# A change to a kernel

A Trainium2 kernel in Tile. Each change is traced through the code before it is run; then its result is given, and at the end why.

## The inputs

From the reference program:

~~~python
D_MODEL = 1024
BATCH = 1
SEQ = 512
DEPTH = 1
NSA_HEADS = 8
NSA_KV_GROUPS = 2
HEAD_DIM = 64
Q_PER_KV = NSA_HEADS // NSA_KV_GROUPS
NSA_WIDTH = NSA_HEADS * HEAD_DIM
KV_WIDTH = NSA_KV_GROUPS * HEAD_DIM
CMP_BLOCK = 32
CMP_STRIDE = 16
CMP_HIDDEN = 256
SLC_BLOCK = 64
SLC_TOPK = 16
SLC_QBLOCK = 64
WINDOW = 512
WIN_BLOCK = 128
FORCE_BONUS = 1000.0
SSM_GROUP = 16
SSM_GROUPS = 32
SSM_STATE = 64
SSM_WIDTH = SSM_GROUPS * SSM_GROUP
D_FF = 2816
RMS_EPS = 1e-6
IN_WIDTH = NSA_WIDTH + 6 * KV_WIDTH + 3 * NSA_HEADS + SSM_WIDTH + 2 * D_MODEL
kernel_name = "nsa_s5_gated_macaron_layer"
~~~

The reference program's inputs, by name, type and shape:

~~~text
x: float32 [1, 512, 1024]
ffn1_norm: float32 [1, 1024]
ffn1_w_gate: float32 [1, 1024, 2816]
ffn1_w_up: float32 [1, 1024, 2816]
ffn1_w_down: float32 [1, 2816, 1024]
mix_norm: float32 [1, 1024]
w_in: float32 [1, 1024, 3864]
q_norm: float32 [1, 64]
k_norm_cmp: float32 [1, 64]
k_norm_slc: float32 [1, 64]
k_norm_win: float32 [1, 64]
cmp_pos_k: float32 [1, 32, 64]
cmp_pos_v: float32 [1, 32, 64]
cmp_k_w1: float32 [1, 2048, 256]
cmp_k_w2: float32 [1, 256, 64]
cmp_v_w1: float32 [1, 2048, 256]
cmp_v_w2: float32 [1, 256, 64]
w_nsa_proj: float32 [1, 512, 1024]
ssm_lambda_re: float32 [1, 32, 64]
ssm_lambda_im: float32 [1, 32, 64]
ssm_log_step: float32 [1, 32]
ssm_b_re: float32 [1, 32, 64, 16]
ssm_b_im: float32 [1, 32, 64, 16]
ssm_c_re: float32 [1, 32, 16, 64]
ssm_c_im: float32 [1, 32, 16, 64]
ssm_d: float32 [1, 32, 16]
ssm_glu_w: float32 [1, 512, 2048]
w_out: float32 [1, 1024, 1024]
ffn2_norm: float32 [1, 1024]
ffn2_w_gate: float32 [1, 1024, 2816]
ffn2_w_up: float32 [1, 1024, 2816]
ffn2_w_down: float32 [1, 2816, 1024]
~~~

## The kernel

This version passes the check below. Parts that the changes do not touch are left out, as marked.

~~~python
import math
from contextlib import ExitStack
import numpy as np
import concourse.bass as bass
import concourse.tile as tile
from concourse import mybir
from concourse.masks import make_identity
F32 = mybir.dt.float32
F32R = mybir.dt.float32r
BF16 = mybir.dt.bfloat16
I32 = mybir.dt.int32
AF = mybir.ActivationFunctionType
ALU = mybir.AluOpType
AX = mybir.AxisListType
D = 1024
T = 512
FF = 2816
KD = D // 128
KF = FF // 128
HEADS = 8
NEG = -1e30
EPS = 1e-6
SLAB_W = {"blk": 1024, "tokk": 1024, "tokv": 840, "cmpk": 1024, "cmpv": 1024, "prod": 0, "pair": 4096}
PRI = 2000
NRAW = 5
NW = 3
SPRI = 0
LAG = 2
PVLAG = 3
PADA, PADB, PADC, PADD = 4, 0, 0, 4
EX = (0, 2, 3, 4, 7)
NH = 58
PUMP = (4, 2, 3)
STEP = (1, 3, 2, 3, 4, 3, 4, 2)
WIDE = ("ffn1",)
WARM = 9
CUT = ((0, 256), (256, 512), (512, 1024))
MAGIC = 12582912.0
FF1_CHUNKS = [(0, 6), (6, 12), (12, 17), (17, 22)]
HEAD = 4
PAIR_CHUNKS = [2, 2, 2, 3]
LEAD = "D1"
SEQ = ["2D65D7N43", "26D57N43"] + ["26D57ND43"] * 4 + ["26D57N43", "26D57N43", "26D57D43"]
def fast_steps():
    ends = [HEAD]
    for n in PAIR_CHUNKS:
        ends.append(ends[-1] + 2 * n)
    down = []
    for c, e in enumerate(ends):
        b = ends[c - 1] if c else 0
        down.append([[(c, d, f) for f in (g, g + 1) for d in range(h, h + 4)]
                     for h in range(0, KD, 4) for g in range(b, e, 2)])
    steps = [("plain", f) for f in range(HEAD)]
    queue = down.pop(0)
    left = list(PAIR_CHUNKS)
    for i, seq in enumerate([LEAD] + SEQ):
        for ch in seq:
            if ch == "D":
                steps.append(("down", queue.pop(0)))
            else:
                steps.append(("prod", i if ch == "N" else max(i - 1, 0), "P1" if ch == "N" else "P" + ch))
        if i:
            left[0] -= 1
# ... lines 64 to 68 left out
def fast_plan(p):
    out = []
    for st in fast_steps()[0]:
        if st[0] == "plain":
            f = st[1]
            out += [("blk", [(f"{p}_w_{nm}", k * 128, f * 128) for k in range(KD)]) for nm in ("gate", "up")]
        elif st[0] == "down":
            out.append(("blk", [(f"{p}_w_down", f * 128, d * 128) for _, d, f in st[1]]))
        else:
            out.append(("pair" if st[2] == "P1" else "prod", (p,) + st[1:]))
    return out
O_Q, O_KC, O_VC, O_KS, O_VS, O_KW, O_VW, O_NG, O_U, O_GN, O_GS = (
    0, 512, 640, 768, 896, 1024, 1152, 1280, 1304, 1816, 2840)
def ffn_down_order(c0, c1):
    order = [(d, f) for d in (0, 1) for f in range(c0, c1 - 1)]
    order += [(0, c1 - 1), (1, c1 - 1)]
    order += [(d, f) for d in range(2, KD) for f in range(c0, c1)]
    return order
def ffn_groups(p, c0, c1):
    head = [[0, 1]] if c0 == 0 and p in WIDE else []
    return head + [[f] for f in range(c0 + 2 * len(head), c1)]
def gu_order(fs):
    if len(fs) > 1:
        return [(f, nm, k) for k in range(KD) for f in fs for nm in ("gate", "up")]
    return [(f, nm, k) for f in fs for nm in ("gate", "up") for k in range(KD)]
def ffn_blocks(p, chunks):
    out = []
    for c0, c1 in chunks:
        for fs in ffn_groups(p, c0, c1):
            out += [(f"{p}_w_{nm}", k * 128, f * 128) for f, nm, k in gu_order(fs)]
        out += [(f"{p}_w_down", f * 128, d * 128) for d, f in ffn_down_order(c0, c1)]
    return out
def proj(col):
    return [("w_in", k * 128, col) for k in range(KD)]
def stream_plan():
    plan = []
    def blks(lst):
        assert len(lst) % 8 == 0
        for i in range(0, len(lst), 8):
            plan.append(("blk", lst[i:i + 8]))
    blks(ffn_blocks("ffn1", FF1_CHUNKS))
    cols = {"u": O_U, "kc": O_KC, "vc": O_VC, "q": O_Q, "gs": O_GS, "gn": O_GN}
    for kind in M1_ORDER + FILL:
        if kind[0] in cols:
            blks(proj(cols[kind[0]] + 128 * kind[1]))
        elif kind[0] == "gl":
            m = kind[1]
            blks([("ssm_glu_w", k * 128, D + m * 128) for k in range(4)]
                 + [("ssm_glu_w", k * 128, m * 128) for k in range(4)])
        elif kind[0] in SLAB_W:
            plan.append(kind)
    for m in range(0, KD, 2):
        if m > 2:
            blks(proj(O_GN + 128 * m))
            blks(proj(O_GN + 128 * (m + 1)))
        blks([("w_nsa_proj", k * 128, (m + a) * 128) for a in range(2) for k in range(4)])
    for m in range(KD):
        blks([("w_out", k * 128, m * 128) for k in range(KD)])
    return plan + fast_plan("ffn2")
SM = {}
_o = 0
for _n, _w in (("g1", 8), ("gm", 8), ("g2", 8), ("qn", 1), ("knc", 1), ("kns", 1), ("knw", 1),
               ("posk", 16), ("posv", 16), ("w2k", 256), ("w2v", 128),
               ("lr", 16), ("li", 16), ("ls", 16), ("dd", 16),
               ("br", 256), ("bi", 256), ("cr", 256), ("ci", 256)):
    SM[_n] = (_o, _o + _w)
    _o += _w
SM_W = _o
M1_ORDER = [("u", 0), ("u", 1), ("u", 2), ("u", 3), ("kc", 0), ("tokk", 0), ("S", 0), ("tokk", 1),
            ("cmpk", 0), ("cmpk", 1), ("vc", 0), ("S", 1), ("tokv", 0), ("tokv", 1), ("S", 2), ("cmpk", 2),
            ("tokv", 2), ("q", 0), ("Y", 1), ("kt", 0), ("cmpv", 0), ("cmpk", 3), ("Y", 0), ("cmpv", 1),
            ("q", 1), ("S", 3), ("cmpv", 2), ("ck", 0), ("q", 2), ("Y", 2), ("cmpv", 3), ("cv", 0),
            ("ck", 1), ("q", 3), ("Y", 3)]
FILL = [("gs", 2), ("gs", 1), ("gs", 0), ("gl", 1), ("gs", 3), ("gl", 0), ("gs", 5), ("gl", 2), ("gs", 4),
        ("gl", 4), ("gl", 5), ("gl", 3), ("gs", 6), ("gl", 6), ("gs", 7), ("gn", 3), ("gn", 2), ("gn", 1),
        ("gl", 7), ("gn", 0)]
class Stream:
    def __init__(self, tc, nc, pool, dram, plan):
        self.nc, self.pool, self.dram, self.plan, self.tc = nc, pool, dram, plan, tc
        self.off = []
        o = 0
        for kind, _ in plan:
            self.off.append(o)
            o += SLAB_W[kind] * 128
        self.raw, self.hi, self.lo = {}, {}, {}
        self.pairs, self.big = {}, None
        self.nload = self.nsplit = 0
        self.cur = -1
        self.pos = 8
    def load(self, upto, first=None):
        while self.nload <= min(upto, len(self.plan) - 1):
            i = self.nload
            if self.plan[i][0] in ("prod", "pair"):
                self.nload += 1
                continue
            w = SLAB_W[self.plan[i][0]]
            t = self.pool.tile([128, 1024], F32, name="wraw", tag="wraw", bufs=NRAW)
# ... lines 166 to 171 left out
    def cuts(self, i, w):
        return [slice(a, b) for a, b in CUT] if i == 0 else [slice(0, w)]
    def split(self, upto, between=None):
        nc = self.nc
        while self.nsplit <= min(upto, len(self.plan) - 1):
# ... lines 177 to 180 left out
            if kind in ("prod", "pair"):
                hi = self.pool.tile([128, 1024], F32R, name="whi", tag="whi", bufs=NW)
                lo = self.pool.tile([128, 1024], F32R, name="wlo", tag="wlo", bufs=NW)
# ... lines 184 to 187 left out
            elif kind not in ("cmpk", "cmpv"):
                hi = self.pool.tile([128, 1024], F32R, name="whi", tag="whi", bufs=NW)
                lo = self.pool.tile([128, 1024], F32R, name="wlo", tag="wlo", bufs=NW)
# ... lines 191 to 200 left out
        at = [j for j, e in enumerate(self.plan) if e[0] == "pair" and e[1][:2] == (p, i)]
        if not at or (p, i) in self.pairs:
# ... lines 203 to 213 left out
    def operand(self, p, i, nm):
# ... lines 215 to 218 left out
        if nm == "P6":
            add(a11, a11, a21)
        elif nm == "P7":
            add(a12, a12, a11)
            add(a11, a11, a22, ALU.subtract)
        elif nm == "P3":
            del self.pairs[p, i]
        return {"P1": a11, "P2": a12, "P6": a11, "P5": a21, "P7": a11, "P4": a22, "P3": a12}[nm]
    def slab(self, kind):
        for s in (self.cur,):
            self.hi.pop(s, None)
            self.lo.pop(s, None)
            self.raw.pop(s, None)
        self.cur += 1
        s = self.cur
        assert self.plan[s][0] == kind, (self.plan[s][0], kind)
        with self.tc.high_priority(offset=SPRI if s else 0):
            self.split(s + NW - 1)
        self.load(s + NRAW)
        return self.hi.get(s), self.lo.get(s), self.raw.get(s)
    def blk(self):
        if self.pos == 8:
            self.hl = self.slab("blk")
            self.pos = 0
        c = slice(self.pos * 128, (self.pos + 1) * 128)
        self.pos += 1
        return self.hl[0][:, c], self.hl[1][:, c]
def build(ctx, tc, xT_in, wstream, small_in, out):
    nc = tc.nc
    DU, DQ, DX = nc.sync, nc.sync, nc.sync
    V, S, G, PE = nc.vector, nc.scalar, nc.gpsimd, nc.tensor
    ctx.enter_context(tc.manual_schedule(engines={mybir.EngineType.PE}))
    cp = ctx.enter_context(tc.tile_pool(name="const", bufs=1))
    wp = ctx.enter_context(tc.tile_pool(name="wts", bufs=1))
    hp = ctx.enter_context(tc.tile_pool(name="heap", bufs=1))
    pp = ctx.enter_context(tc.tile_pool(name="psum", bufs=1, space=bass.MemoryType.PSUM))
    dp = ctx.enter_context(tc.tile_pool(name="dram", bufs=1, space=bass.MemoryType.DRAM))
    def H(name, dt=F32):
        return hp.tile([128, 512], dt, name=name, tag="h", bufs=NH)
    def B8(name, dt=F32):
        return hp.tile([128, 2048], dt, name=name, tag="b", bufs=4)
    def PS(name="ps"):
        return pp.tile([128, 512], F32, name=name, tag="ps", bufs=8)
# ... lines 262 to 266 left out
    sm = cp.tile([128, SM_W], F32, name="sm")
# ... lines 268 to 276 left out
    def smc(n, a=0, b=None):
        s, e = SM[n]
        return sm[:, s + a:(s + b if b is not None else e)]
    ident = cp.tile([128, 128], F32, name="ident")
    make_identity(nc, ident)
    ones = cp.tile([128, 128], F32, name="ones")
    G.memset(ones, 1.0)
    bd2 = cp.tile([128, 2], F32, name="bd2")
# ... lines 285 to 287 left out
    causal = cp.tile([128, 512], F32, name="causal")
# ... lines 289 to 291 left out
    cneg = cp.tile([128, 4, 32], F32, name="cneg")
# ... lines 293 to 295 left out
    c01 = cp.tile([128, 4, 32], F32, name="c01")
# ... lines 297 to 299 left out
    def rsqrt(src, scale, n, name, eps=EPS):
        w = cp.tile([128, 4, n], F32, name=name)
        x, y, u, v = (w[:, i, :] for i in range(4))
        V.tensor_scalar(x, src, scale, eps, op0=ALU.mult, op1=ALU.add)
        V.tensor_scalar(y.bitcast(I32), x.bitcast(I32), -0.5, 1597463007.0, op0=ALU.mult, op1=ALU.add)
        for _ in range(3):
            V.scalar_tensor_tensor(u, y, -0.5, x, op0=ALU.mult, op1=ALU.mult)
            V.tensor_tensor(v, u, y, op=ALU.mult)
            V.scalar_tensor_tensor(y, v, 1.5, y, op0=ALU.add, op1=ALU.mult)
        return y
    def mm3(ps, w, xh, xl, start, stop):
        hi, lo = w
        PE.matmul(ps, hi, xh, start=start, stop=False)
        PE.matmul(ps, lo, xh, start=False, stop=False)
        PE.matmul(ps, hi, xl, start=False, stop=stop)
    def feed(d, x, gain, xgh, xgl):
        h, l = H("xgh", F32R), H("xgl", F32R)
        S.activation(h, x, AF.Copy, scale=gain)
        V.scalar_tensor_tensor(l, x, gain, h, op0=ALU.mult, op1=ALU.subtract)
        xgh[d], xgl[d] = h, l
    class Norm:
        def __init__(self, nm):
            self.nm, self.acc = nm, None
        def add(self, x):
            if self.acc is None:
                self.acc = H("nacc")
                S.activation(self.acc, x, AF.Square)
            else:
                sq = H("nsq")
                S.activation(sq, x, AF.Square)
                (V if self.nm == "1" else G).tensor_tensor(self.acc, self.acc, sq, op=ALU.add)
        def a(self):
            ps = PS("nps")
            for t in range(4):
                PE.matmul(ps[:, t:t + 1], self.acc[:, t * 128:(t + 1) * 128], ones[:, 0:1],
                          start=True, stop=True)
            self.r = rsqrt(ps[:, 0:4], 1.0 / D, 4, f"nr_{self.nm}")
            self.acc = None
            dg = H("ndg")
            V.tensor_tensor(dg.rearrange("p (a b) -> p a b", a=4),
                            ident[:, None, :].to_broadcast([128, 4, 128]),
                            self.r[:, :, None].to_broadcast([128, 4, 128]), op=ALU.mult)
            self.dg = dg
        def b(self):
            ps = PS("nps2")
            PE.matmul(ps, ones, self.dg, start=True, stop=True)
            R = H("R")
            S.activation(R, ps, AF.Copy)
            self.dg = None
            self.R = R
    def ffn(p, chunks, xgh, xgl, norm, xT, nxt, tick, tock, wide=False):
        held = []
        def finish(f, pair, act):
            g = H("g")
            V.tensor_tensor(g, pair["gate"], norm.R, op=ALU.mult)
            th = H("th")
            S.activation(th, g, AF.Tanh, scale=0.5)
            u = H("u")
            V.tensor_tensor(u, pair["up"], norm.R, op=ALU.mult)
            V.scalar_tensor_tensor(g, th, 1.0, g, op0=ALU.add, op1=ALU.mult)
            V.tensor_tensor(u, g, u, op=ALU.mult)
            if wide and f < 8:
                if f % 4 == 0:
                    wt[0] = B8("ahb", F32R), B8("alb", F32R)
                ah, al = (x[:, (f % 4) * 512:(f % 4) * 512 + 512] for x in wt[0])
            else:
                ah, al = H("ah", F32R), H("al", F32R)
            S.activation(ah, u, AF.Copy)
# ... lines 368 to 370 left out
        for ci, (c0, c1) in enumerate(chunks):
            act = {}
            for fs in ffn_groups(p, c0, c1):
                pairs = {f: {nm: PS("gu") for nm in ("gate", "up")} for f in fs}
                for i, (f, nm, k) in enumerate(gu_order(fs)):
                    mm3(pairs[f][nm], ws.blk(), xgh[k], xgl[k], k == 0, k == KD - 1)
                    if i == KD - 1 and held:
                        norm.b()
                        while held:
                            finish(*held.pop(0))
                if fs[0] == 0:
                    norm.a()
                    held = [(f, pairs[f], act) for f in fs]
                else:
                    for f in fs:
                        finish(f, pairs[f], act)
                for f in fs:
                    tick()
                pairs = None
            last = ci == len(chunks) - 1
            if last:
                for k in range(KD):
# ... lines 393 to 396 left out
            for d, f in ffn_down_order(c0, c1):
# ... lines 398 to 401 left out
                if left[d] == 0:
                    ps = pss.pop(d)
                    if last:
                        nxt(d, ps)
                    else:
                        V.scalar_tensor_tensor(xT[d], ps, 0.25, xT[d], op0=ALU.mult, op1=ALU.add)
                    tock(ci)
    def fast_ffn(p, gname, x, norm, xgh, xgl, home, nxt):
        steps, ends = fast_steps()
        X = {}
# ... lines 412 to 416 left out
        def cut(q, k, nms):
            h, l = H("xqh", F32R), H("xql", F32R)
            S.activation(h, q, AF.Copy)
            V.tensor_tensor(l, q, h, op=ALU.subtract)
            for nm, c in zip(nms, (a, b)):
                X[nm, k] = h[:, c], l[:, c]
        def side1():
            for k in range(4):
                for j in (k, k + 4):
                    xn[j] = H("xn")
                    V.scalar_tensor_tensor(xn[j], x[j], smc(gname, j, j + 1), norm.R, op0=ALU.mult, op1=ALU.mult)
                    x[j] = None
                hl = H("xqhl", F32R)
                S.activation(hl[:, a], xn[k][:, a], AF.Copy)
                V.tensor_tensor(hl[:, b], xn[k][:, a], hl[:, a], op=ALU.subtract)
                X["P1", k] = hl[:, a], hl[:, b]
                cut(xn[k + 4], k, ("P2", "P3"))
        def side2():
            for k in range(4):
                q = tt[k] = H("xt")
                V.tensor_tensor(q[:, a], xn[k][:, a], xn[k][:, b], op=ALU.subtract)
                V.scalar_tensor_tensor(q[:, b], q[:, a], -1.0, xn[k + 4][:, b], op0=ALU.mult, op1=ALU.subtract)
                cut(q, k, ("P5", "P6"))
        def side3():
            for k in range(4):
                q = H("xt")
                V.tensor_tensor(q[:, a], xn[k + 4][:, b], xn[k][:, b], op=ALU.subtract)
                V.scalar_tensor_tensor(q[:, b], tt.pop(k)[:, b], -1.0, xn[k + 4][:, a],
                                       op0=ALU.mult, op1=ALU.subtract)
                xn[k] = xn[k + 4] = None
                cut(q, k, ("P7", "P4"))
        def parts(f, u):
            ah, al = H("ah", F32R), H("al", F32R)
            S.activation(ah, u, AF.Copy)
            V.tensor_tensor(al, u, ah, op=ALU.subtract)
            act[f] = (ah, al)
        def plain_end(f, ps):
            g = H("g")
            V.tensor_tensor(g, ps["gate"], norm.R, op=ALU.mult)
            th = H("th")
            S.activation(th, g, AF.Tanh, scale=0.5)
            u = H("u")
            V.tensor_tensor(u, ps["up"], norm.R, op=ALU.mult)
            V.scalar_tensor_tensor(g, th, 1.0, g, op0=ALU.add, op1=ALU.mult)
            V.tensor_tensor(u, g, u, op=ALU.mult)
            parts(f, u)
        def quarter(f, half, c):
            if f not in ut:
                ut[f] = H("u")
            th = H("th")
            S.activation(th[:, 0:256], c[:, 0:256], AF.Tanh, scale=0.5)
            V.scalar_tensor_tensor(th[:, 0:256], th[:, 0:256], 1.0, c[:, 0:256], op0=ALU.add, op1=ALU.mult)
            V.tensor_tensor(ut[f][:, 256 * half:256 * half + 256], th[:, 0:256], c[:, 256:512], op=ALU.mult)
        def product(i, nm):
# ... lines 471 to 474 left out
            ps = bank[i, bk]
            hi, lo, _ = ws.slab("pair" if nm == "P1" else "prod")
            last = nm in ("P4", "P2", "P3")
            n = 0
# ... lines 479 to 492 left out
            if nm == "P2":
# ... lines 494 to 496 left out
                quarter(f0, 0, c)
            elif nm == "P7":
                c = H("mc")
                V.scalar_tensor_tensor(c, bank[i, "C"], -1.0, cq.pop((i, "P7")), op0=ALU.mult, op1=ALU.subtract)
# ... lines 501 to 534 left out
        held = None
# ... lines 536 to 569 left out
    s5d = {(nme, t): dp.tile([128, 512], F32, name=f"s5{nme}{t}") for nme in ("vr", "vi", "er", "ei") for t in range(4)}
    def s5_fetch(t):
        for nme in ("vr", "vi", "er", "ei"):
            x = H(nme)
            nc.sync.dma_start(x, s5d[nme, t])
            s5[nme][t] = x
# ... lines 576 to 578 left out
        V.tensor_scalar(n, r, 1.4426950408889634, MAGIC, op0=ALU.mult, op1=ALU.add)
        yield
        V.tensor_scalar(n, n, MAGIC, None, op0=ALU.subtract)
# ... lines 582 to 589 left out
        V.scalar_tensor_tensor(p, p, 1.0, r, op0=ALU.add, op1=ALU.mult)
        V.tensor_scalar(p, p, 1.0, None, op0=ALU.add)
        yield
        V.tensor_scalar(q, n, 0.5, -0.25, op0=ALU.mult, op1=ALU.add)
        V.tensor_scalar(q, q, MAGIC, None, op0=ALU.add)
        V.tensor_scalar(q, q, MAGIC, None, op0=ALU.subtract)
        yield
        V.tensor_tensor(n, n, q, op=ALU.subtract)
# ... lines 598 to 602 left out
    def floor2(o, x):
        V.tensor_scalar(o, x, 0.5, -0.25, op0=ALU.mult, op1=ALU.add)
        V.tensor_scalar(o, o, MAGIC, None, op0=ALU.add)
        V.tensor_scalar(o, o, MAGIC, None, op0=ALU.subtract)
    def s5_prep():
        A = H("s5a")
# ... lines 609 to 612 left out
        V.tensor_tensor(a[2], lr, step, op=ALU.mult)
# ... lines 614 to 623 left out
        V.tensor_scalar(n, n, MAGIC, None, op0=ALU.subtract)
# ... lines 625 to 633 left out
        V.tensor_tensor(z, r, r, op=ALU.mult)
# ... lines 635 to 638 left out
        V.scalar_tensor_tensor(s, p, 1.0, r, op0=ALU.add, op1=ALU.mult)
# ... lines 640 to 643 left out
        V.tensor_scalar(c, p, 1.0, None, op0=ALU.add)
# ... lines 645 to 653 left out
        V.tensor_tensor(e1, o, c, op=ALU.mult)
        V.tensor_tensor(e2, n, s, op=ALU.mult)
        V.tensor_tensor(e1, e1, e2, op=ALU.add)
        V.tensor_tensor(sinw, e1, z, op=ALU.mult)
        yield
        V.tensor_tensor(e1, n, c, op=ALU.mult)
        V.tensor_tensor(e2, o, s, op=ALU.mult)
        V.tensor_tensor(e1, e1, e2, op=ALU.subtract)
        V.tensor_tensor(cosw, e1, z, op=ALU.mult)
# ... lines 663 to 667 left out
        def cmul(orr, oi, xr, xi, yr, yi):
            V.tensor_tensor(a[4], xr, yr, op=ALU.mult)
            V.tensor_tensor(a[5], xi, yi, op=ALU.mult)
            V.tensor_tensor(orr, a[4], a[5], op=ALU.subtract)
            V.tensor_tensor(a[4], xr, yi, op=ALU.mult)
            V.tensor_tensor(a[5], xi, yr, op=ALU.mult)
            V.tensor_tensor(oi, a[4], a[5], op=ALU.add)
# ... lines 675 to 679 left out
        rho = cp.tile([128, 16], F32, name="rho")
        V.tensor_tensor(a[4], mag, mag, op=ALU.mult)
        V.tensor_tensor(rho, a[4], a[4], op=ALU.mult)
# ... lines 683 to 685 left out
        V.tensor_scalar(am, pr[1], 1.0, None, op0=ALU.subtract)
        V.tensor_tensor(a[4], lr, lr, op=ALU.mult)
        V.tensor_tensor(a[5], li, li, op=ALU.mult)
        V.tensor_tensor(den, a[4], a[5], op=ALU.add)
        V.reciprocal(den, den)
        yield
        V.tensor_tensor(a[4], am, lr, op=ALU.mult)
        V.tensor_tensor(a[5], pi[1], li, op=ALU.mult)
        V.tensor_tensor(a[4], a[4], a[5], op=ALU.add)
        V.tensor_tensor(kr, a[4], den, op=ALU.mult)
        yield
        V.tensor_tensor(a[4], pi[1], lr, op=ALU.mult)
        V.tensor_tensor(a[5], am, li, op=ALU.mult)
        V.tensor_tensor(a[4], a[4], a[5], op=ALU.subtract)
        V.tensor_tensor(ki, a[4], den, op=ALU.mult)
# ... lines 701 to 704 left out
        W = [B8("wre"), B8("wim")]
# ... lines 706 to 708 left out
        t1, t2 = H("s5t1"), H("s5t2")
# ... lines 710 to 744 left out
        for hf in range(2):
# ... lines 746 to 764 left out
            for T4 in (2 * hf, 2 * hf + 1):
                X = [H("xr"), H("xi")]
# ... lines 767 to 832 left out
    def pump(n):
        with tc.high_priority(offset=-PRI):
            for _ in range(n):
                next(gen, None)
# ... lines 837 to 844 left out
    with tc.manual_schedule(engines={mybir.EngineType.Activation, mybir.EngineType.DVE}):
# ... lines 846 to 857 left out
        gk = cp.tile([128, 3], F32, name="gk")
# ... lines 859 to 862 left out
    spill = dp.tile([KD, 128, 512], F32, name="xspill")
    def after1(d, ps):
        x = xT[d]
        V.scalar_tensor_tensor(x, ps, 0.25, x, op0=ALU.mult, op1=ALU.add)
        feed(d, x, smc("gm", d, d + 1), xmh, xml)
        nm.add(x)
        DX.dma_start(spill[d], x)
        xT[d] = None
    ffn("ffn1", FF1_CHUNKS, xgh, xgl, n1, xT, after1, lambda: pump(PUMP[0]),
        lambda ci: pump(PUMP[1 if ci == 0 else 2]))
    for _ in gen:
        pass
    def gelu2(ps, n):
        y, w = H("ge1"), H("ge2")
        S.activation(y[:, :n], ps, AF.Square)
        V.tensor_scalar(w[:, :n], y[:, :n], 0.044715, 1.0, op0=ALU.mult, op1=ALU.add)
        V.tensor_tensor(w[:, :n], ps, w[:, :n], op=ALU.mult)
        S.activation(y[:, :n], w[:, :n], AF.Tanh, scale=math.sqrt(2.0 / math.pi))
        V.scalar_tensor_tensor(y[:, :n], y[:, :n], 1.0, ps, op0=ALU.add, op1=ALU.mult)
        return y[:, :n]
    Sst = {}
    ud = [dp.tile([128, 512], F32, name=f"ud{t}") for t in range(4)]
    gd = [[dp.tile([128, 512], F32, name=f"gd{t}{x}") for x in range(2)] for t in range(4)]
    Up = [None] * 4
    def mm_proj(ps):
        for k in range(KD):
            mm3(ps, ws.blk(), xmh[k], xml[k], k == 0, k == KD - 1)
    def u_evac(t, ps):
        u = H("u5")
        V.tensor_tensor(u.rearrange("p (a j) -> p j a", a=4), ps.rearrange("p (j a) -> p j a", a=4),
                        nm.R.rearrange("p (j a) -> p j a", a=4), op=ALU.mult)
        DU.dma_start(ud[t], u)
        up = H("up")
        src = ud[t].rearrange("(q c) (a j) -> a c q j", q=4, a=4)
        for a_ in range(4):
            DU.dma_start(up[32 * a_:32 * a_ + 32].rearrange("p (q j) -> p q j", q=4), src[a_])
        Up[t] = up
    upend = []
    s5_fetch(0)
    for t in range(4):
        ps = PS("pu")
        mm_proj(ps)
        upend.append(ps)
        if t == 0:
# ... lines 907 to 914 left out
    R = nm.R
    r = nm.r
    rx = cp.tile([128, 3, 4], F32, name="rx")
    V.tensor_tensor(rx[:, 0], r, r, op=ALU.mult)
    V.tensor_scalar(rx[:, 1], r, 0.5, None, op0=ALU.mult)
    def cmp_evac(ps):
        e = H("kce")
        ev = e.rearrange("p (g s) -> p g s", g=2)
        pv = ps.rearrange("p (s a) -> p a s", a=2)
        rv = R.rearrange("p (s a) -> p a s", a=2)
        for g in range(2):
            h = slice(64 * g, 64 * g + 64)
            for a_ in range(2):
                V.tensor_tensor(ev[64 * a_:64 * a_ + 64, g, :], pv[h, a_, :], rv[h, a_, :], op=ALU.mult)
        return e
    def cmp_blocks(e, pos):
        bq = []
        ev = e.rearrange("p (g s q) -> p q g s", g=2, q=8)
        for hf in range(2):
            b = H("bq")
            G.tensor_tensor(b[:, :496].rearrange("p (q g i) -> p q g i", q=8, g=2),
                            ev[:, :, :, hf:hf + 31],
                            smc(pos, 8 * hf, 8 * hf + 8)[:, :, None, None].to_broadcast([128, 8, 2, 31]),
                            op=ALU.add)
            bq.append(b)
        return bq
    blkc = {}
    def cmp_proj(nme):
        ps = PS("pc")
        mm_proj(ps)
        blkc[nme] = cmp_blocks(cmp_evac(ps), {"kc": "posk", "vc": "posv"}[nme])
    def s5_state(t):
# ... lines 947 to 959 left out
        V.tensor_tensor(m[0], pv[0], er, op=ALU.mult)
        V.tensor_tensor(m[1], pv[1], ei, op=ALU.mult)
        V.tensor_tensor(m[2], pv[0], ei, op=ALU.mult)
        V.tensor_tensor(m[3], pv[1], er, op=ALU.mult)
# ... lines 964 to 974 left out
        V.tensor_tensor(p0, sr, er, op=ALU.mult)
        V.tensor_tensor(p1, si, ei, op=ALU.mult)
        V.tensor_tensor(p2, si, er, op=ALU.mult)
        V.tensor_tensor(p3, sr, ei, op=ALU.mult)
# ... lines 979 to 987 left out
    def s5_out(t):
        ps = PS("s5y")
# ... lines 990 to 997 left out
        g = gelu2(ps, 512)
        gh, gl = H("gh", F32R), H("gl", F32R)
        S.activation(gh, g, AF.Copy)
        V.tensor_tensor(gl, g, gh, op=ALU.subtract)
        for x, (tl, lst) in enumerate(((gh, gT[0]), (gl, gT[1]))):
            DU.dma_start(gd[t][x], tl.bitcast(F32))
            o = H("gT", F32R)
# ... lines 1005 to 1023 left out
    def tok_k_end():
        kraw = [H("kraw0"), H("kraw1")]
        ksum = cp.tile([128, 4, 4], F32, name="ksum")
# ... lines 1027 to 1048 left out
    gate = cp.tile([128, 4, 24], F32, name="gate")
    def tok_v(s_):
        if s_ == 0:
            st_["pv"] = [PS("pv") for _ in range(4)]
        pvt = st_["pv"]
        hi, lo, _ = ws.slab("tokv")
        for kk in range(3 if s_ < 2 else 2):
            k = 3 * s_ + kk
            c = slice(kk * 280, (kk + 1) * 280)
# ... lines 1058 to 1062 left out
    def tok_v_end():
        pvt = st_.pop("pv")
        for t in range(4):
            for b in range(2):
                v4 = V2[b][t // 2].rearrange("p (t g c) -> p t g c", t=2, g=2)[:, t % 2]
                src = pvt[t][:, b * 128:(b + 1) * 128].rearrange("p (g d) -> p g d", g=2)
                S.activation(v4[:, :, 0:64], src, AF.Copy, scale=r[:, t:t + 1])
                V.scalar_tensor_tensor(v4[:, :, 64:128], src, r[:, t:t + 1], v4[:, :, 0:64],
                                       op0=ALU.mult, op1=ALU.subtract)
            S.activation(gate[:, t, :], pvt[t][:, 256:280], AF.Tanh, scale=rx[:, 1, t:t + 1])
        V.tensor_scalar(gate, gate, 0.5, 0.5, op0=ALU.mult, op1=ALU.add)
    K2 = []
    def k_turn():
        kd = st_.pop("kd")
        for i in range(4):
            ps = PS("kt")
            for t in range(4):
                PE.transpose(ps[:, t * 128:(t + 1) * 128], kd[t][:, i * 128:(i + 1) * 128], ident)
            k2, tmp = H("k2", F32R), H("k2t", F32R)
            gcol = gk[:, i // 2:i // 2 + 1]
            S.activation(k2[0:64], ps[0:64], AF.Copy, scale=gcol[0:64])
            S.activation(tmp[64:128], ps[64:128], AF.Copy, scale=gcol[64:128])
            V.scalar_tensor_tensor(k2[64:128], ps[64:128], gcol[64:128], tmp[64:128],
                                   op0=ALU.mult, op1=ALU.subtract)
            K2.append(k2)
    VC = H("VC", F32R)
# ... lines 1089 to 1102 left out
    def cmp_k_end():
        hk = st_.pop("cmpk")
        ps = PS("kc")
        for hf in range(2):
            PE.matmul(ps[:, 0:62], smc("w2k", hf * 128, hf * 128 + 128), hk[:, hf * 62:hf * 62 + 62],
                      start=hf == 0, stop=hf == 1)
        kcs = H("kcs")
        S.activation(kcs[:, 0:62], ps[:, 0:62], AF.Square)
        st_["kc"] = ps, kcs
    def cmp_k_norm():
        ps, kcs = st_.pop("kc")
# ... lines 1114 to 1121 left out
        tv = tmp[:, 0:62].rearrange("p (g i) -> p g i", g=2)
        S.activation(k2v[0:64], kv3[0:64], AF.Copy, scale=gk[0:64, 2:3])
        S.activation(tv[64:128], kv3[64:128], AF.Copy, scale=gk[64:128, 2:3])
        V.scalar_tensor_tensor(k2v[64:128], kv3[64:128], gk[64:128, 2:3], tv[64:128],
                               op0=ALU.mult, op1=ALU.subtract)
# ... lines 1127 to 1130 left out
    def cmp_v_mid():
        hv = st_.pop("cmpv")
        hrep = H("hrep")
        V.memset(hrep, 0.0)
        hrv = hrep.rearrange("p (f g r i) -> p f g r i", f=2, g=2, r=4)
        for hf in range(2):
            V.tensor_copy(hrv[:, hf, :, :, 0:31],
                          hv[:, hf * 62:hf * 62 + 62].rearrange("p (g i) -> p g i", g=2)[:, :, None, :]
                          .to_broadcast([128, 2, 4, 31]))
        st_["hrep"] = hrep
    def cmp_v_end():
        hrep = st_.pop("hrep")
        ps = PS("vc")
        for g in range(2):
            for hf in range(2):
                PE.matmul(ps[:, g * 64:g * 64 + 64], hrep[:, hf * 256 + g * 128:hf * 256 + g * 128 + 128],
                          smc("w2v", hf * 64, hf * 64 + 64), start=hf == 0, stop=hf == 1)
        vcv = VC[:, 0:256].rearrange("p (g c) -> p g c", g=2)
        psv = ps[:, 0:128].rearrange("p (g d) -> p g d", g=2)
        S.activation(vcv[:, :, 0:64], psv, AF.Copy, scale=0.5)
        V.scalar_tensor_tensor(vcv[:, :, 64:128], psv, 0.5, vcv[:, :, 0:64], op0=ALU.mult, op1=ALU.subtract)
    Qh, Ql = [None] * HEADS, [None] * HEADS
    qsq = {}
    def q_tile(t):
        ps = PS("pq")
        mm_proj(ps)
        qsq[t] = H("qsq")
        S.activation(qsq[t], ps, AF.Square)
        for e in range(2):
            hd = 2 * t + e
            a_, b = slice(64 * e, 64 * e + 64), slice(64 - 64 * e, 128 - 64 * e)
            Qh[hd], Ql[hd] = H("qh", F32R), H("ql", F32R)
            S.activation(Qh[hd][a_], ps[a_], AF.Copy)
            V.tensor_tensor(Ql[hd][a_], ps[a_], Qh[hd][a_], op=ALU.subtract)
            for x in (Qh[hd], Ql[hd]):
                DQ.dma_start(x[b].bitcast(F32), x[a_].bitcast(F32))
    qs = cp.tile([128, 4, 8], F32, name="qs")
    def q_scale():
        pq2 = st_.pop("pq2")
        V.tensor_tensor(qs, pq2[:, 0:32].rearrange("p (a b) -> p a b", a=4),
                        rx[:, 0, :, None].to_broadcast([128, 4, 8]), op=ALU.mult)
        qy = rsqrt(qs.rearrange("p a b -> p (a b)"), 1.0 / 64, 32, "qn_")
        V.scalar_tensor_tensor(qs, qy.rearrange("p (a b) -> p a b", a=4), 0.125,
                               r[:, :, None].to_broadcast([128, 4, 8]), op0=ALU.mult, op1=ALU.mult)
    def q_sums(t):
        if t == 0:
            st_["pq2"] = PS("pq2")
        sq = qsq.pop(t)
        for tt in range(4):
            PE.matmul(st_["pq2"][:, tt * 8 + 2 * t:tt * 8 + 2 * t + 2], sq[:, tt * 128:(tt + 1) * 128], bd2,
                      start=True, stop=True)
    for kind, i in M1_ORDER[4:]:
        if kind in ("kc", "vc"):
            cmp_proj(kind)
        elif kind == "S":
            s5_state(i)
        elif kind == "Y":
            s5_out(i)
        elif kind == "tokk":
            tok_k(i)
            if i == 1:
                tok_k_end()
        elif kind == "tokv":
            tok_v(i)
            if i == 2:
                tok_v_end()
        elif kind == "kt":
            k_turn()
        elif kind in ("cmpk", "cmpv"):
            cmp_hidden(kind, i, blkc["kc" if kind == "cmpk" else "vc"])
            if i == 3:
                del blkc["kc" if kind == "cmpk" else "vc"]
        elif kind == "q":
            q_tile(i)
            if i:
                q_sums(i - 1)
        elif kind == "ck":
            (cmp_k_end, cmp_k_norm)[i]()
        elif kind == "cv":
            cmp_v_mid()
    s5.clear()
    ms = [None] * KD
    tg, tn = {}, {}
    def filler():
        for kind, m in FILL:
            if kind == "gl":
                pv, pg = PS("fv"), PS("fg")
                for ps in (pg, pv):
                    for k in range(4):
                        mm3(ps, ws.blk(), gT[0][k], gT[1][k], k == 0, k == 3)
                        yield
                t1 = H("ft1")
                S.activation(t1, pg, AF.Tanh, scale=0.25)
                a_ = H("fa")
                V.scalar_tensor_tensor(a_.rearrange("p (j a) -> p a j", a=4),
                                       t1.rearrange("p (a j) -> p a j", a=4), 1.0,
                                       pv.rearrange("p (a j) -> p a j", a=4), op0=ALU.add, op1=ALU.mult)
                V.scalar_tensor_tensor(a_, tg.pop(m), 1.0, a_, op0=ALU.add, op1=ALU.mult)
                ms[m] = a_
            else:
                px = PS("fx")
                for k in range(KD):
                    mm3(px, ws.blk(), xmh[k], xml[k], k == 0, k == KD - 1)
                    yield
                t1 = H("fs")
                V.tensor_tensor(t1, px, R, op=ALU.mult)
                S.activation(t1, t1, AF.Tanh, scale=0.5)
                (tg if kind == "gs" else tn)[m] = t1
    fill = filler()
    def pad(n):
        for _ in range(n):
            next(fill, None)
    PTc = [None, None]
    csc = {}
    def c_scores(g):
        ps = PS("cs")
        for hh in range(4):
            PE.matmul(ps, k2z[g][:, hh * 128:hh * 128 + 128], Qh[4 * g + hh], start=hh == 0, stop=False)
            PE.matmul(ps, k2z[g][:, hh * 128:hh * 128 + 128], Ql[4 * g + hh], start=False, stop=hh == 3)
        sc = H("csc")
        S.activation(sc, ps, AF.Copy)
        csc[g] = sc
    def c_soft(g):
        ps = PS("cs2")
        for t in range(4):
            PE.transpose(ps[:, t * 128:(t + 1) * 128], csc[g][:, t * 128:(t + 1) * 128], ident)
        sc = H("csc")
        csc[g] = sc
        v4 = lambda x: x.rearrange("p (t h c) -> p t h c", t=4, h=4)
        b4 = [128, 4, 4, 32]
        V.tensor_tensor(v4(sc), v4(ps), cneg[:, :, None, :].to_broadcast(b4), op=ALU.add)
        cm = cp.tile([128, 3, 4, 4], F32, name=f"cm{g}")
# ... lines 1263 to 1275 left out
    def c_turn(g):
        sc = csc.pop(g)
        ps = PS("ct")
        for t in range(4):
            PE.transpose(ps[:, t * 128:(t + 1) * 128], sc[:, t * 128:(t + 1) * 128], ident)
        h, l = H("pch", F32R), H("pcl", F32R)
        S.activation(h, ps, AF.Copy)
        V.tensor_tensor(l, ps, h, op=ALU.subtract)
        PTc[g] = (h, l)
    oh, ol = [None] * 4, [None] * 4
    att = {}
    def scores(hd, b, t):
        g, n = hd // 4, (t + 1) * 128
        ps = PS("sc")
        x = slice(t * 128, (t + 1) * 128)
        k2 = K2[2 * b + g]
        PE.matmul(ps[:, :n], Qh[hd][:, x], k2[:, :n], start=True, stop=False)
        PE.matmul(ps[:, :n], Ql[hd][:, x], k2[:, :n], start=False, stop=True)
        w = cp.tile([128, 8], F32, name="aw", tag="aw", bufs=8)
        p = H("P")
        V.tensor_tensor_reduce(p[:, :n], ps[:, :n], causal[:, 512 - n:], 1.0, -3.0e38,
                               op0=ALU.add, op1=ALU.max, accum_out=w[:, 0:1])
        qc = qs[:, t, hd:hd + 1]
        V.tensor_scalar(w[:, 1:2], w[:, 0:1], qc, -1.0, op0=ALU.mult, op1=ALU.mult)
        S.activation(p[:, :n], p[:, :n], AF.Exp, bias=w[:, 1:2], scale=qc, accum_out=w[:, 2:3])
        V.reciprocal(w[:, 3:4], w[:, 2:3])
        V.tensor_scalar(p[:, :n], p[:, :n], w[:, 3:4], gate[:, t, 8 * (b + 1) + hd:8 * (b + 1) + hd + 1],
                        op0=ALU.mult, op1=ALU.mult)
        att[hd, b, t] = p
    PT = {}
    def turn(hd, b, t):
        p, n = att.pop((hd, b, t)), (t + 1) * 128
        if t == 0:
            PT[hd, b] = (B8("pth", F32R), B8("ptl", F32R))
        h, l = (x.rearrange("p (k q) -> p k q", k=4)[:, 0:t + 1, t * 128:n] for x in PT[hd, b])
        ps = PS("pt")
        for k in range(t + 1):
            PE.transpose(ps[:, k * 128:(k + 1) * 128], p[:, k * 128:(k + 1) * 128], ident)
        pv = ps[:, :n].rearrange("p (k q) -> p k q", k=t + 1)
        S.activation(h, pv, AF.Copy)
        V.tensor_tensor(l, pv, h, op=ALU.subtract)
    po = {}
    of = {}
    def weigh(hd, b):
# ... lines 1320 to 1327 left out
        ps = po[hd]
# ... lines 1329 to 1334 left out
        if b == 1:
# ... lines 1336 to 1341 left out
            V.tensor_tensor(of[pr_][64 * e:64 * e + 64], ps[0:64], tmp[0:64], op=ALU.add)
            Qh[hd] = Ql[hd] = None
            if e:
                o = of.pop(pr_)
                oh[pr_], ol[pr_] = H("oh", F32R), H("ol", F32R)
                S.activation(oh[pr_], o, AF.Copy)
                G.tensor_tensor(ol[pr_], o, oh[pr_], op=ALU.subtract)
    units = [(hd, b, t) for hd in range(HEADS) for b in range(2) for t in range(4)]
    extra = dict(zip(EX, (lambda: c_soft(0), lambda: c_soft(1), cmp_v_end, lambda: c_turn(0), lambda: c_turn(1))))
    pad(PADA)
    q_sums(3)
    q_scale()
    pad(PADB)
    c_scores(0)
    pad(PADD)
    c_scores(1)
    pad(PADC)
    pend = []
    for i in range(len(units) + LAG + PVLAG):
        if i < len(units):
            scores(*units[i])
        pad(STEP[min(i, 7)] if i < len(units) else 4)
        if i in extra:
            extra[i]()
        if LAG <= i < len(units) + LAG:
            u = units[i - LAG]
            turn(*u)
            if u[2] == 3:
                pend.append((i + PVLAG - 1, u))
        while pend and pend[0][0] <= i:
            u = pend.pop(0)[1]
            weigh(u[0], u[1])
    for _ in fill:
        pass
    for _, u in pend:
        weigh(u[0], u[1])
    gT = K2 = V2 = VC = PTc = k2z = None
    mh, ml = [None] * KD, [None] * KD
    for m in range(0, KD, 2):
        if m > 2:
            for a_ in range(2):
                ps = PS("gn")
                mm_proj(ps)
                t1 = H("gt")
                V.tensor_tensor(t1, ps, R, op=ALU.mult)
                S.activation(t1, t1, AF.Tanh, scale=0.5)
                tn[m + a_] = t1
        for a_ in range(2):
            ps = PS("ns")
            for k in range(4):
                mm3(ps, ws.blk(), oh[k], ol[k], k == 0, k == 3)
            t1 = tn.pop(m + a_)
            V.scalar_tensor_tensor(t1, t1, 1.0, ps, op0=ALU.add, op1=ALU.mult)
            V.scalar_tensor_tensor(t1, ms[m + a_], 0.25, t1, op0=ALU.mult, op1=ALU.add)
            ms[m + a_] = None
            h, l = H("mh", F32R), H("ml", F32R)
            S.activation(h, t1, AF.Copy)
            V.tensor_tensor(l, t1, h, op=ALU.subtract)
            mh[m + a_], ml[m + a_] = h, l
    xgh, xgl = [None] * KD, [None] * KD
    n2 = Norm("2")
    home = dp.tile([KD, 128, 512], F32, name="xhome")
    for m in range(KD):
        x = H("x2")
        nc.sync.dma_start(x, spill[m])
        xT[m] = x
    for m in range(KD):
        ps = PS("wo")
# ... lines 1410 to 1412 left out
        V.scalar_tensor_tensor(x, ps, 0.5, x, op0=ALU.mult, op1=ALU.add)
        if m % 4 == 0:
            wide = B8("xglb", F32R)
        h, l = H("xgh", F32R), wide[:, (m % 4) * 512:(m % 4) * 512 + 512]
        S.activation(h, x, AF.Copy, scale=smc("g2", m, m + 1))
        V.scalar_tensor_tensor(l, x, smc("g2", m, m + 1), h, op0=ALU.mult, op1=ALU.subtract)
        xgh[m], xgl[m] = h, l
# ... lines 1420 to 1422 left out
    def after2(d, ps, x):
        V.scalar_tensor_tensor(x, ps, 0.25, x, op0=ALU.mult, op1=ALU.add)
        nc.sync.dma_start(out[d * 128:(d + 1) * 128, :], x)
    fast_ffn("ffn2", "g2", xT, n2, xgh, xgl, home, after2)
def pack(inp):
    A = {k: np.asarray(v) for k, v in inp.items()}
    W = {k: A[k][0] for k in ("ffn1_w_gate", "ffn1_w_up", "ffn1_w_down", "w_in", "w_nsa_proj",
                              "ssm_glu_w", "w_out", "ffn2_w_gate", "ffn2_w_up", "ffn2_w_down")}
    wi = W["w_in"]
    tokk = np.concatenate([wi[:, O_KS:O_KS + 128], wi[:, O_KW:O_KW + 128]], 1).reshape(8, 128, 256)
    tokv = np.concatenate([wi[:, O_VS:O_VS + 128], wi[:, O_VW:O_VW + 128], wi[:, O_NG:O_NG + 24]],
                          1).reshape(8, 128, 280)
    tokv = np.concatenate([tokv, np.zeros((1, 128, 280), tokv.dtype)], 0)
    def cmpw(w):
        return w.reshape(16, 2, 64, 256).transpose(1, 2, 0, 3).reshape(128, 16 * 256)
    cw = {"cmpk": cmpw(A["cmp_k_w1"][0]), "cmpv": cmpw(A["cmp_v_w1"][0])}
    parts = []
    for kind, v in stream_plan():
        if kind == "blk":
            s = np.stack([W[n][r:r + 128, c:c + 128] for n, r, c in v], 1)
        elif kind == "prod":
            continue
        elif kind == "pair":
            p, i, _ = v
            for f in (HEAD + 2 * i, HEAD + 2 * i + 1):
# ... lines 1448 to 1450 left out
            continue
        elif kind == "tokk":
            s = tokk[v * 4:v * 4 + 4].transpose(1, 0, 2)
        elif kind == "tokv":
            s = tokv[v * 3:v * 3 + 3].transpose(1, 0, 2)
        else:
            s = cw[kind][:, v * 1024:(v + 1) * 1024]
        parts.append(np.ascontiguousarray(s).reshape(-1))
    wstream = np.concatenate(parts)
    def col(v):
        return v.reshape(8, 128).T
    def dup(v):
        return np.concatenate([v, v])[:, None]
    def pos(p):
        return p.reshape(16, 2, 64).transpose(1, 2, 0).reshape(128, 16)
    def gp(v):
        return v.reshape(16, 128).T
# ... lines 1468 to 1484 left out
def kernel(**inputs):
    import concourse.bacc as bacc
    from concourse.bass_utils import run_bass_kernel_spmd
    nc = bacc.Bacc("TRN2", target_bir_lowering=False, num_devices=1)
    arrays = pack(inputs)
    aps = [nc.dram_tensor(n, a.shape, F32, kind="ExternalInput").ap() for n, a in arrays.items()]
    out = nc.dram_tensor("outT", (D, T), F32, kind="ExternalOutput").ap()
    with tile.TileContext(nc) as tc, ExitStack() as ctx:
        build(ctx, tc, *aps, out)
    r = run_bass_kernel_spmd(nc, [arrays], core_ids=[0])
    return np.ascontiguousarray(r.results[0]["outT"].T)[None]
~~~

## The check

Each version is built for the chip and then run in the instruction-level simulator with its race detector on. The run must end, and the outputs must be finite and agree with the reference within bounds. A version can fail by a data race, a semaphore race, a deadlock, NaN or inf, wrong values, a read of memory that it has not written, or a refusal by the build. The simulator fills memory that was never written with NaN and refuses most reads of bytes that still belong to an earlier tile. Tile gives a tile its slot at its first write; tiles of one tag take their slots in the order in which the code first writes them, while other ready work may be reordered; a deadlock over slots is found when the kernel is built. The race detector takes semaphore waits and drains, with what follows from them, as order. Queue order serves between TensorE's matmuls and transposes, except in the row-tile case below; on another engine it does not order a compute instruction's write after an earlier compute instruction's read, whatever the distance. It also counts as data races, when nothing orders them, two engines on one PSUM bank and 32-partition quadrant, reads included; two matmuls from different row tiles of one tiling mode into one bank and quadrant; and two Pool instructions in which different Q7 cores both read or both write the same 16 partitions, the cores being counted from each operand's start partition. A wait on an engine's compute instruction covers its earlier compute instructions. Most reads of SBUF or PSUM bytes last written under another tensor's name are refused, padding included.

## Change 1, to the kernel above

~~~diff
--- before.py
+++ after.py
@@ -118,9 +118,6 @@
         elif kind[0] in SLAB_W:
             plan.append(kind)
     for m in range(0, KD, 2):
-        if m > 2:
-            blks(proj(O_GN + 128 * m))
-            blks(proj(O_GN + 128 * (m + 1)))
         blks([("w_nsa_proj", k * 128, (m + a) * 128) for a in range(2) for k in range(4)])
     for m in range(KD):
         blks([("w_out", k * 128, m * 128) for k in range(KD)])
@@ -136,12 +133,12 @@
 SM_W = _o
 M1_ORDER = [("u", 0), ("u", 1), ("u", 2), ("u", 3), ("kc", 0), ("tokk", 0), ("S", 0), ("tokk", 1),
             ("cmpk", 0), ("cmpk", 1), ("vc", 0), ("S", 1), ("tokv", 0), ("tokv", 1), ("S", 2), ("cmpk", 2),
-            ("tokv", 2), ("q", 0), ("Y", 1), ("kt", 0), ("cmpv", 0), ("cmpk", 3), ("Y", 0), ("cmpv", 1),
-            ("q", 1), ("S", 3), ("cmpv", 2), ("ck", 0), ("q", 2), ("Y", 2), ("cmpv", 3), ("cv", 0),
-            ("ck", 1), ("q", 3), ("Y", 3)]
-FILL = [("gs", 2), ("gs", 1), ("gs", 0), ("gl", 1), ("gs", 3), ("gl", 0), ("gs", 5), ("gl", 2), ("gs", 4),
+            ("tokv", 2), ("q", 0), ("Y", 1), ("gs", 2), ("kt", 0), ("cmpv", 0), ("cmpk", 3), ("Y", 0), ("gs", 1),
+            ("cmpv", 1), ("q", 1), ("S", 3), ("cmpv", 2), ("ck", 0), ("q", 2), ("Y", 2), ("gs", 0), ("cmpv", 3),
+            ("cv", 0), ("ck", 1), ("q", 3), ("Y", 3)]
+FILL = [("gs", 3), ("gl", 1), ("gs", 5), ("gl", 0), ("gl", 2), ("gs", 4),
         ("gl", 4), ("gl", 5), ("gl", 3), ("gs", 6), ("gl", 6), ("gs", 7), ("gn", 3), ("gn", 2), ("gn", 1),
-        ("gl", 7), ("gn", 0)]
+        ("gl", 7), ("gn", 0), ("gn", 4), ("gn", 5), ("gn", 6), ("gn", 7)]
 class Stream:
     def __init__(self, tc, nc, pool, dram, plan):
         self.nc, self.pool, self.dram, self.plan, self.tc = nc, pool, dram, plan, tc
@@ -1179,6 +1176,12 @@
         for tt in range(4):
             PE.matmul(st_["pq2"][:, tt * 8 + 2 * t:tt * 8 + 2 * t + 2], sq[:, tt * 128:(tt + 1) * 128], bd2,
                       start=True, stop=True)
+    tg, tn = {}, {}
+    def branch_gate(kind, m, px):
+        t1 = H("fs")
+        V.tensor_tensor(t1, px, R, op=ALU.mult)
+        S.activation(t1, t1, AF.Tanh, scale=0.5)
+        (tg if kind == "gs" else tn)[m] = t1
     for kind, i in M1_ORDER[4:]:
         if kind in ("kc", "vc"):
             cmp_proj(kind)
@@ -1204,13 +1207,17 @@
             q_tile(i)
             if i:
                 q_sums(i - 1)
+        elif kind == "gs":
+            ps = PS("fx")
+            mm_proj(ps)
+            branch_gate(kind, i, ps)
+            ps = None
         elif kind == "ck":
             (cmp_k_end, cmp_k_norm)[i]()
         elif kind == "cv":
             cmp_v_mid()
     s5.clear()
     ms = [None] * KD
-    tg, tn = {}, {}
     def filler():
         for kind, m in FILL:
             if kind == "gl":
@@ -1232,10 +1239,7 @@
                 for k in range(KD):
                     mm3(px, ws.blk(), xmh[k], xml[k], k == 0, k == KD - 1)
                     yield
-                t1 = H("fs")
-                V.tensor_tensor(t1, px, R, op=ALU.mult)
-                S.activation(t1, t1, AF.Tanh, scale=0.5)
-                (tg if kind == "gs" else tn)[m] = t1
+                branch_gate(kind, m, px)
     fill = filler()
     def pad(n):
         for _ in range(n):
@@ -1378,14 +1382,6 @@
     gT = K2 = V2 = VC = PTc = k2z = None
     mh, ml = [None] * KD, [None] * KD
     for m in range(0, KD, 2):
-        if m > 2:
-            for a_ in range(2):
-                ps = PS("gn")
-                mm_proj(ps)
-                t1 = H("gt")
-                V.tensor_tensor(t1, ps, R, op=ALU.mult)
-                S.activation(t1, t1, AF.Tanh, scale=0.5)
-                tn[m + a_] = t1
         for a_ in range(2):
             ps = PS("ns")
             for k in range(4):
~~~

### Trace

1. Hunks in diff order.
 - `stream_plan`: drops the two `proj(O_GN + ...)` slabs for m = 4 and 6, which is four "blk" slabs.
 - `M1_ORDER` / `FILL`: gs 2, gs 1 and gs 0 move out of `FILL` into `M1_ORDER`. gn 4 to 7 are appended to `FILL`.
 - `tg, tn` move up, and `branch_gate` is added (an "h" tile, one DVE op, one ScalarE op).
 - The dispatch gains a "gs" branch with `PS("fx")`, `mm_proj` and `ps = None`.
 - `filler` calls `branch_gate` instead of its own four lines.
 - The tail loses its gn block (`PS("gn")`, `H("gt")`).

2. Does the weight stream match its consumers? The plan walks `M1_ORDER + FILL`. "gs" and "gn" are both in `cols`, so each entry gives one 8-block slab at `O_GS + 128*m` or `O_GN + 128*m`. Around the first insertion the plan order is q 0, gs 2, cmpv 0, cmpk 3, since "Y" and "kt" have no slab. The consumers run `q_tile(0)`, `s5_out(1)`, `mm_proj` for gs 2, `k_turn`, `cmp_hidden("cmpv", 0)`. `mm_proj` calls `ws.blk()` eight times, exactly one slab, so `pos` returns to 8 before `ws.slab("cmpv")` asserts its kind. The second insertion runs cmpk 3, gs 1, cmpv 1. The third runs q 2, gs 0, cmpv 3. Both agree with the plan. `M1_ORDER[4:]` still skips only the four u entries.

3. The `FILL` side: does `tg.pop(m)` always find its key? gl 1 needs tg[1] (M1), gl 0 and gl 2 need M1's entries. gl 4 follows gs 4, gl 5 follows gs 5, gl 3 follows gs 3, gl 6 follows gs 6, gl 7 follows gs 7. All are present. The gn entries in `FILL` are 3, 2, 1, 0, 4, 5, 6, 7, so the tail's `tn.pop(m + a_)` finds 0 to 7. The order of the gs/gn slabs relative to gl slabs is the same list in plan and generator.

4. Does the generator finish before the tail takes slabs? `FILL` now has 20 - 3 + 4 = 21 entries, each with 8 yields: 168. The pads are PADA 4 + PADD 4, then 1+3+2+3+4+3+4 = 20 for i = 0 to 6, 57*2 = 114 for i = 7 to 63, and 5*4 = 20, in total 162. Six yields remain, and gn 7's epilogue. `for _ in fill: pass` drains them before the w_nsa_proj matmuls. No other `ws` call stands in the attention loop's printed lines. This closes in order.

5. `pack` builds from `stream_plan()` and `Stream.off` from the same plan, so the offsets shift together. The first pair index is looked up by scanning `self.plan` in the printed line, not by a constant. The inside of `load`, `fetch` and `pack` is partly left out.

6. Names and operands. `R = nm.R` is bound before the M1 loop, and `cmp_evac` already uses it there. `branch_gate` writes t1 from PSUM `px` and SBUF `R`: one PSUM input, as the Trainium skill requires of VectorE. The Tanh is in place on ScalarE and reads bytes that DVE has just written under the same tile name. Tile tracks that dependency. xmh/xml are complete before the u projections, which use the same `mm_proj`. The arithmetic is the old one: V multiply by R, then Tanh with scale 0.5, matching the tail's removed copy.

7. PSUM: can the "fx" bank find a slot in M1? Eight slots of one tag. At gs 2 the four "pv" have been popped by `tok_v_end`. At gs 1 no pq2 stands yet beyond what precedes q 1. At gs 0 the printed holders are pq2, plus `st_["kc"]` from ck 0, plus whatever `cmp_hidden` holds, partly left out. q 3 runs soon after with pq2 and one projection bank in the same way. The new bank is released by one DVE op that needs an "h" slot only. Nothing keeps this bank through attention. Each matmul group starts with `k == 0` in a full bank of its own, so `has_written` is cleared before accumulation.

8. "h" slots, NH = 58: can three earlier gate tiles starve the tag? By code order, tg + ms + tn counts the gate entries done. A gl swaps its tg for an ms. Before: 0 at attention start, then 3 after three entries, 4 after five, 6 after nine. After: 3 at the start, 4 after one, 5 after three, 6 after six. The heads give Q tiles back as they finish (two each, at about i = 8h + 12, less two oh/ol per pair).
 Net of that, the old peak while scores run is about 3 and the new one about 5. `filler` no longer rebinds `t1` in the gs/gn branch, so gl's "ft1" may stay named until the next gl, one more slot.

9. What is the base? Printed holders at attention start include xmh/xml 16, R 1, Qh/Ql 16, gT 8, K2 4, VC 1, that is 46, and hrep until `cmp_v_end` and the two csc tiles until `c_turn`. V2 and k2z are allocated in left-out lines. Counting them as six "h" tiles gives 52. With PTc (4) and three gates at i = 11 the old kernel would hold 59 besides its P tiles, which contradicts the passing constant 58, so they cannot all be "h" tiles. With 46: 46 + PTc 4 + gates 5 + stale t1 1 = 56, and two slots remain for P tiles and short temporaries.

10. Is running short a cycle or only a wait? A P tile is given back by `turn`, whose results go into tag "b" and PSUM, not "h". At i = 2 `turn(0)` needs P0 only, and PE's place in its order does not wait on P2's slot until `turn(2)` at i = 4, or until PSUM runs out. A late P therefore waits for an earlier P to be turned. With two slots for P, unit i and unit i-1 sit in them, and `turn` comes LAG = 2 steps later. PE issues scores(i) into one of eight banks, then turn(i-2), which frees the slot that P(i) waits for. That closes as a stall rather than a cycle, provided PSUM does not fill. Apart from the extras, filler holds about three banks, scores up to three, with one for "pt" and one for po: about eight. The margin is thin.

11. End of attention. gn 4 to 7 keep four more tiles, but eight heads of Q are gone by then (minus 16, plus 8 for oh/ol). Previously "gt" tiles were made in the tail beside mh/ml. Now the tail makes none. gT, K2, V2, VC, PTc and k2z have had their last reads before the tail, so mh/ml and x2 find room. No slot cycle is visible there.

12. M1 "h" pressure: +1 from gs 2, +2 from gs 1, +3 from gs 0 while Q tiles fill. `s5_state`, `s5_out` and `cmp_hidden` are partly left out, so the total cannot be formed. Nothing printed shows an "h" release waiting on a later "h" tile.

13. Weighing. Indices, stream order, values and synchronisation all close. No raw semaphore or engine-order assumption is added. The riskiest new access is `t1 = H("fs")` in M1, held until its gl. It is closed, as far as printed lines go, by `tg.pop(m)` early in `FILL` and by `att.pop` in `turn`, which returns P slots without needing another "h" tile. The residual danger is a build-time slot deadlock. The forecast is a pass.

Verdict before the run: it passes the check (chance of passing: 75 in 100).

### Result

The version deadlocked.

~~~text
DeadlockException: Deadlock detected!
Tile fa_5044 (needed by I-5045, InstTensorScalarPtr from kernel.py::1232) is waiting for a slot of tag 'h' of pool 'heap' (bufs=58); all of that tag's slots are held by R_3383, VC_3487, fa_4842, fs_4129, fs_4505, fs_4729, fs_4940, ft1_5042, gT_4091, gT_4097, gT_4229, gT_4235, gT_4463, gT_4469, gT_4637, gT_4643, k2_4137, k2_4147, k2_4157, k2_4167, pch_4894, pch_4990, pcl_4895, pcl_4991, qh_4060, qh_4317, qh_4323, qh_4422, qh_4428, qh_4596, qh_4602, ql_4061, ql_4318, ql_4324, ql_4423, ql_4429, ql_4597, ql_4603, v2_3482, v2_3483, v2_3484, v2_3485, xgh_3043, xgh_3069, xgh_3103, xgh_3143, xgh_3183, [cut]
Tile whi_5271 (needed by I-5273, InstActivation from kernel.py::190) is waiting for a slot of tag 'whi' (without tag= or offset=, a tile's tag is its name) of pool 'wts' (bufs=3); all of that tag's slots are held by whi_4945, whi_5049, whi_5161.
Tile wraw_5503 (needed by I-5504, InstDMACopy from kernel.py::165) is waiting for a slot of tag 'wraw' (without tag= or offset=, a tile's tag is its name) of pool 'wts' (bufs=5); all of that tag's slots are held by wraw_4949, wraw_5053, wraw_5165, wraw_5275, wraw_5391.
If the tiles on a line above must be live at the same time, raise bufs= for their tag or give some of them another tag.
  line 1488, in kernel: with tile.TileContext(nc) as tc, ExitStack() as ctx:
~~~

## Trying a fix

Tag 'h' holds all 58 slots; its list is cut after five xgh names. The printed names before xgh make 42: R, VC, one fa, four fs, one ft1, eight gT, four k2, four pch/pcl, fourteen qh/ql and four v2. The cut rest is likely the sixteen xgh/xgl. fa_5044 belongs to gl 0 at i = 9. ft1_5042 and gs 0's tile are released only after fa_5044 is written, so the wait is a cycle; P tiles play no part. The change starts attention with three gates and still puts gs 3 and gs 5 before gl 0. The whi and wraw lines follow from the stopped queue. A repair can take fewer tiles per gl and later gate additions; raising NH costs SBUF that the printed code cannot vouch for.

~~~diff
--- before.py
+++ after.py
@@ -137,7 +137,7 @@
             ("cmpv", 1), ("q", 1), ("S", 3), ("cmpv", 2), ("ck", 0), ("q", 2), ("Y", 2), ("gs", 0), ("cmpv", 3),
             ("cv", 0), ("ck", 1), ("q", 3), ("Y", 3)]
-FILL = [("gs", 3), ("gl", 1), ("gs", 5), ("gl", 0), ("gl", 2), ("gs", 4),
-        ("gl", 4), ("gl", 5), ("gl", 3), ("gs", 6), ("gl", 6), ("gs", 7), ("gn", 3), ("gn", 2), ("gn", 1),
-        ("gl", 7), ("gn", 0), ("gn", 4), ("gn", 5), ("gn", 6), ("gn", 7)]
+FILL = [("gs", 3), ("gl", 1), ("gl", 0), ("gl", 2), ("gl", 3), ("gs", 5), ("gl", 5), ("gs", 4),
+        ("gl", 4), ("gs", 6), ("gl", 6), ("gs", 7), ("gl", 7), ("gn", 3), ("gn", 2), ("gn", 1),
+        ("gn", 0), ("gn", 4), ("gn", 5), ("gn", 6), ("gn", 7)]
 class Stream:
     def __init__(self, tc, nc, pool, dram, plan):
@@ -1227,10 +1227,9 @@
                         mm3(ps, ws.blk(), gT[0][k], gT[1][k], k == 0, k == 3)
                         yield
-                t1 = H("ft1")
-                S.activation(t1, pg, AF.Tanh, scale=0.25)
                 a_ = H("fa")
-                V.scalar_tensor_tensor(a_.rearrange("p (j a) -> p a j", a=4),
-                                       t1.rearrange("p (a j) -> p a j", a=4), 1.0,
-                                       pv.rearrange("p (a j) -> p a j", a=4), op0=ALU.add, op1=ALU.mult)
+                av = a_.rearrange("p (j a) -> p a j", a=4)
+                S.activation(av, pg.rearrange("p (a j) -> p a j", a=4), AF.Tanh, scale=0.25)
+                V.scalar_tensor_tensor(av, av, 1.0, pv.rearrange("p (a j) -> p a j", a=4),
+                                       op0=ALU.add, op1=ALU.mult)
                 V.scalar_tensor_tensor(a_, tg.pop(m), 1.0, a_, op0=ALU.add, op1=ALU.mult)
                 ms[m] = a_
~~~

Each gl now needs one temporary fewer: Tanh writes the permuted view of fa, and the product reuses that view elementwise. Four gates precede gl 2 at i = 9, giving 52 + 4 + 1 = 57. Early gl entries postpone further gates until Q tiles retire. Plan and generator share FILL, so the slabs still match. The new risk is 58 occupied slots around i = 13, 19, 21, 27 and 29, where left-out `weigh` temporaries could close another cycle; a pass remains more likely. Chance of passing: 66 in 100.

The patched version passed the check.

The run confirms cutting gl's temporaries and reordering `FILL` together, not either hunk alone; the patched version was not run on a chip. The patch cures the slot cycle and keeps the moved gates, giving up the old spacing between gl entries. "P tiles play no part" is false: they hold no slot, but the P of i = 10 waits behind `fa`, which stops PE before head 1's last `scores`.

## Why change 1 failed

A tile whose first write alone lets its inputs go needs a slot beside them, and later first writes of its tag queue behind it. That comes from the order of first writes within one tag.

Before the change, gl 0 was the sixth entry of `FILL`. Its epilogue ran on the 49th call, at i = 17, after head 1's last `scores` and before gs 5.

On a chip. The build stops while the instructions are being ordered, so no program exists and nothing reaches a chip.

The trace in hindsight. Step 9 went wrong. It rejected V2 as "h" tiles because "the old kernel would hold 59", but it counted 16 Q tiles at i = 11. Head 0's pair is last read by `scores` at i = 7, so that figure is at most 57 (in the printed lines `k2z` too is last read before the loop, in `c_scores`) and contradicts nothing.

The indexing `V2[b][t // 2].rearrange("p (t g c) -> p t g c", t=2, g=2)` gives four 512-wide tiles, which the message names. Step 9's 56, plus four V2, less two Q, is 58, before the new `fa`. That sum also omitted `a_ = H("fa")`.

Step 10 then took the shortage for "a stall rather than a cycle", assuming only P tiles compete. It never placed gl 0 in the unit loop. The printed names hold no `P` tile: the slots that `turn` had freed by then were taken again, and the `P` of i = 10 stands behind `fa` in tag order, so no further P slot can come free.

Step 8 counted gates but never located gl 0 at i = 9, eight units earlier than before. It also dated the return of a Q pair "at about i = 8h + 12", near its `weigh`; the message, stuck on a tile of i = 9, no longer lists head 0's pair, so the slots go back after the last `scores`. Step 8's stale "ft1" does not appear either: the message lists one `ft1`, that of gl 0 itself, and step 9's slot for it is really the live one. Step 12 said that nothing printed shows an "h" release waiting on a later "h" tile, but in `s5_out` the tile `g` is let go only after `gh` and `gl` are written, and in `cmp_blocks` the tile `e` only after both `bq`; the build did not stop there. Step 13 called the gate's slot closed by `tg.pop(m)`, but the instruction that reads that gate writes `a_`, which needs an "h" slot of its own. The stream and yield counts of steps 2 to 4 hold.

To carry over. When entries are moved out of a paced filler, recompute the loop trip at which each later epilogue runs, and count the tag's live tiles there, including the tile that the epilogue writes before it can free its inputs. Test whether later first writes of the same tag stand behind it.
